# Earlier start of the first projection strip: warm-up matmuls on the PE, a split last modulation load, and a separate buffer for the first two modulated tiles

A Trainium2 kernel in raw Bass, reviewed for correctness before it was run.

## The reference

~~~python
import jax, jax.numpy as jnp
from jax import lax
import numpy as np
D_MODEL = 2048
BATCH = 1
SEQ = 256
DEPTH = 1
N_MIXERS = 2
EPS = 1e-6
ML_HEADS = 8
ML_DQK = 128
ML_DV = 256
ML_CHUNK = 64
GATE_CAP = 15.0
SW_HEADS = 32
SW_KV_HEADS = 4
SW_HEAD_DIM = 64
SW_WINDOW = 128
SW_BLOCK = 128
D_FF = 5632
CONV_WIDTH = 3
kernel_name = "hybrid_mlstm_swa_convffn_adaln"
def rms_norm(x, eps=EPS):
    xf = x.astype(jnp.float32)
    return (xf * lax.rsqrt(jnp.mean(xf * xf, axis=-1, keepdims=True) + eps)).astype(x.dtype)
def modulation(c, w_mod, b_mod):
    m = jax.nn.silu(c) @ w_mod + b_mod
    return jnp.split(m[:, None, :], 6, axis=-1)
def mlstm_mixer(h, w_in, gate_bias, h_norm, w_out):
    B, S, _ = h.shape
    H, dk, dv, L = ML_HEADS, ML_DQK, ML_DV, ML_CHUNK
    f32 = jnp.float32
    proj = h @ w_in
    q, k, v, o, g = jnp.split(proj, [H * dk, 2 * H * dk, 2 * H * dk + H * dv, 2 * H * dk + 2 * H * dv], axis=-1)
    g = g.astype(f32) + gate_bias.astype(f32)
    g = GATE_CAP * jnp.tanh(g / GATE_CAP)
    i_pre = g[..., :H]
    log_f = jax.nn.log_sigmoid(g[..., H:])
    q = q.reshape(B, S, H, dk).astype(f32)
    k = k.reshape(B, S, H, dk).astype(f32) * (dk ** -0.5)
    v = v.reshape(B, S, H, dv).astype(f32)
    NC = S // L
    def chunks(t):
        t = t.reshape(B, NC, L, H, *t.shape[3:])
        return jnp.moveaxis(t, (1, 3), (0, 2))
    causal = jnp.tril(jnp.ones((L, L), dtype=bool))
    def step(carry, xs):
        C, n, m = carry
        qc, kc, vc, ic, fc = xs
        b = jnp.cumsum(fc, axis=-1)
        dmat = jnp.where(causal, b[..., :, None] - b[..., None, :] + ic[..., None, :], -jnp.inf)
        m_inter = b + m[..., None]
        m_t = jnp.maximum(m_inter, jnp.max(dmat, axis=-1))
        w_inter = jnp.exp(m_inter - m_t)
        p = jnp.exp(dmat - m_t[..., None]) * jnp.einsum('bhtd,bhsd->bhts', qc, kc)
        num = w_inter[..., None] * jnp.einsum('bhtd,bhdv->bhtv', qc, C) + jnp.einsum('bhts,bhsv->bhtv', p, vc)
        den = w_inter * jnp.einsum('bhtd,bhd->bht', qc, n) + jnp.sum(p, axis=-1)
        h_c = num / jnp.maximum(jnp.abs(den), jnp.exp(-m_t))[..., None]
        total = b[..., -1]
        g_s = total[..., None] - b + ic
        m_new = jnp.maximum(total + m, jnp.max(g_s, axis=-1))
        w_s = jnp.exp(g_s - m_new[..., None])
        decay = jnp.exp(total + m - m_new)
        C_new = decay[..., None, None] * C + jnp.einsum('bhs,bhsd,bhsv->bhdv', w_s, kc, vc)
        n_new = decay[..., None] * n + jnp.einsum('bhs,bhsd->bhd', w_s, kc)
        return (C_new, n_new, m_new), h_c
    init = (jnp.zeros((B, H, dk, dv), f32), jnp.zeros((B, H, dk), f32), jnp.zeros((B, H), f32))
    _, hs = lax.scan(step, init, (chunks(q), chunks(k), chunks(v), chunks(i_pre), chunks(log_f)))
    hs = jnp.moveaxis(hs, (0, 2), (1, 3)).reshape(B, S, H, dv)
    hs = rms_norm(hs) * h_norm.astype(f32).reshape(H, dv)
    out = jax.nn.sigmoid(o.astype(f32)) * hs.reshape(B, S, H * dv)
    return out.astype(h.dtype) @ w_out
def swa_mixer(h, w_qkv, q_norm, k_norm, sinks, w_out):
    B, S, _ = h.shape
    Hq, Hk, hd, BLK = SW_HEADS, SW_KV_HEADS, SW_HEAD_DIM, SW_BLOCK
    G = Hq // Hk
    f32 = jnp.float32
    qkv = h @ w_qkv
    q, k, v = jnp.split(qkv, [Hq * hd, Hq * hd + Hk * hd], axis=-1)
    q = rms_norm(q.reshape(B, S, Hk, G, hd)) * q_norm
    k = rms_norm(k.reshape(B, S, Hk, hd)) * k_norm
    v = v.reshape(B, S, Hk, hd)
    NB = S // BLK
    q_blocks = q.reshape(B, NB, BLK, Hk, G, hd).swapaxes(0, 1)
    def band(t):
        tp = jnp.pad(t, ((0, 0), (BLK, 0), (0, 0), (0, 0)))
        tb = tp.reshape(B, NB + 1, BLK, Hk, hd)
        return jnp.concatenate([tb[:, :-1], tb[:, 1:]], axis=2).swapaxes(0, 1)
    r = jnp.arange(2 * BLK)
    i = jnp.arange(BLK)
    rel = BLK + i[:, None] - r[None, :]
    band_mask = (rel >= 0) & (rel < SW_WINDOW)
    scale = hd ** -0.5
    sink_logits = sinks.astype(f32).reshape(Hk, G)[None, :, :, None, None]
    def block_attn(args):
        j, qb, kb, vb = args
        valid = band_mask & (r[None, :] + j * BLK >= BLK)
        s = jnp.einsum('bikgd,brkd->bkgir', qb.astype(f32), kb.astype(f32)) * scale
        s = jnp.where(valid, s, -jnp.inf)
        sink = jnp.broadcast_to(sink_logits, s.shape[:-1] + (1,))
        p = jax.nn.softmax(jnp.concatenate([s, sink], axis=-1), axis=-1)[..., :-1]
        return jnp.einsum('bkgir,brkd->bikgd', p, vb.astype(f32)).astype(qb.dtype)
    out = lax.map(block_attn, (jnp.arange(NB), q_blocks, band(k), band(v)))
    out = out.swapaxes(0, 1).reshape(B, S, Hq * hd)
    return out @ w_out
def conv_ffn(h, w_up, conv_w, conv_b, w_down):
    S = h.shape[1]
    u = h @ w_up
    up = jnp.pad(u, ((0, 0), (CONV_WIDTH - 1, 0), (0, 0)))
    u = sum(up[:, j:j + S] * conv_w[j] for j in range(CONV_WIDTH)) + conv_b
    gate, val = jnp.split(u, 2, axis=-1)
    return (jax.nn.silu(gate) * val) @ w_down
def setup_inputs(seed: int = 0) -> dict:
    key = jax.random.key(seed)
    ks = jax.random.split(key, 24)
    D, F = D_MODEL, D_FF
    H = ML_HEADS
    ml_in = 2 * H * ML_DQK + 2 * H * ML_DV + 2 * H
    sw_in = (SW_HEADS + 2 * SW_KV_HEADS) * SW_HEAD_DIM
    def nrm(k, shape, scale):
        return jax.random.normal(k, shape, jnp.float32) * scale
    f_bias = jnp.linspace(3.0, 6.0, H, dtype=jnp.float32)
    gate_bias = jnp.concatenate([nrm(ks[4], (H,), 0.1), f_bias + nrm(ks[5], (H,), 0.1)])
    return {
        "x": nrm(ks[0], (BATCH, SEQ, D), 1.0),
        "c": nrm(ks[1], (BATCH, D), 1.0),
        "l0_w_mod": nrm(ks[2], (D, 6 * D), 0.5 * D ** -0.5),
        "l0_b_mod": nrm(ks[3], (6 * D,), 0.01),
        "l0_w_in": nrm(ks[6], (D, ml_in), D ** -0.5),
        "l0_gate_bias": gate_bias,
        "l0_h_norm": 1.0 + nrm(ks[7], (H * ML_DV,), 0.02),
        "l0_w_out": nrm(ks[8], (H * ML_DV, D), (H * ML_DV) ** -0.5),
        "l0_w_up": nrm(ks[9], (D, 2 * F), D ** -0.5),
        "l0_conv_w": nrm(ks[10], (CONV_WIDTH, 2 * F), CONV_WIDTH ** -0.5),
        "l0_conv_b": nrm(ks[11], (2 * F,), 0.01),
        "l0_w_down": nrm(ks[12], (F, D), F ** -0.5),
        "l1_w_mod": nrm(ks[13], (D, 6 * D), 0.5 * D ** -0.5),
        "l1_b_mod": nrm(ks[14], (6 * D,), 0.01),
        "l1_w_qkv": nrm(ks[15], (D, sw_in), D ** -0.5),
        "l1_q_norm": 1.0 + nrm(ks[16], (SW_HEAD_DIM,), 0.02),
        "l1_k_norm": 1.0 + nrm(ks[17], (SW_HEAD_DIM,), 0.02),
        "l1_sinks": nrm(ks[18], (SW_HEADS,), 1.0),
        "l1_w_out": nrm(ks[19], (SW_HEADS * SW_HEAD_DIM, D), (SW_HEADS * SW_HEAD_DIM) ** -0.5),
        "l1_w_up": nrm(ks[20], (D, 2 * F), D ** -0.5),
        "l1_conv_w": nrm(ks[21], (CONV_WIDTH, 2 * F), CONV_WIDTH ** -0.5),
        "l1_conv_b": nrm(ks[22], (2 * F,), 0.01),
        "l1_w_down": nrm(ks[23], (F, D), F ** -0.5),
    }
def reference(x, c, l0_w_mod, l0_b_mod, l0_w_in, l0_gate_bias, l0_h_norm, l0_w_out, l0_w_up, l0_conv_w, l0_conv_b, l0_w_down, l1_w_mod, l1_b_mod, l1_w_qkv, l1_q_norm, l1_k_norm, l1_sinks, l1_w_out, l1_w_up, l1_conv_w, l1_conv_b, l1_w_down):
    mod_params = [(l0_w_mod, l0_b_mod), (l1_w_mod, l1_b_mod)]
    ffn_params = [(l0_w_up, l0_conv_w, l0_conv_b, l0_w_down), (l1_w_up, l1_conv_w, l1_conv_b, l1_w_down)]
    for layer in range(DEPTH):
        sh1, sc1, g1, sh2, sc2, g2 = modulation(c, *mod_params[layer])
        hm = rms_norm(x) * (1.0 + sc1) + sh1
        if layer % N_MIXERS == 0:
            y = mlstm_mixer(hm, l0_w_in, l0_gate_bias, l0_h_norm, l0_w_out)
        else:
            y = swa_mixer(hm, l1_w_qkv, l1_q_norm, l1_k_norm, l1_sinks, l1_w_out)
        x = x + g1 * y
        hf = rms_norm(x) * (1.0 + sc2) + sh2
        x = x + g2 * conv_ffn(hf, *ffn_params[layer])
    return x
_drawn_inputs = setup_inputs
def setup_inputs(seed=0):
    import zlib
    import numpy as np
    out = dict(_drawn_inputs(seed))
    spreads = {}
    factors = {'l0_b_mod': 4.938, 'l0_h_norm': 78.974, 'l0_conv_b': 87.613}
    for name, (base, spread) in spreads.items():
        noise = np.random.default_rng([zlib.crc32(name.encode()), seed]).standard_normal(out[name].shape)
        drawn = base * np.exp(spread * noise) if base else spread * noise
        out[name] = __import__('jax').numpy.asarray(drawn.astype(out[name].dtype))
    for name, factor in factors.items():
        out[name] = (out[name] * factor).astype(out[name].dtype)
    return out
~~~

## The kernel before

This version passed the check below.

Parts that the change does not touch are left out, as marked.

~~~python
import concourse.bass as bass
from concourse import mybir
from contextlib import ExitStack
def hybrid_mlstm_convffn_adaln_kernel(nc, x_d, c_d, w_mod, b_mod, w_in, gate_bias, h_norm, w_out,
                                      w_up, conv_w, conv_b, w_down, out_d):
    f32 = mybir.dt.float32
    f32r = mybir.dt.float32r
    ALU = mybir.AluOpType
    ACT = mybir.ActivationFunctionType
    ds = bass.ds
    P = 128
    SEQ, D = x_d.shape[1], x_d.shape[2]
    TB = SEQ // P
    KT = D // P
    H = gate_bias.shape[0] // 2
    DV = h_norm.shape[0] // H
    DK = (w_in.shape[1] - 2 * H * DV - 2 * H) // (2 * H)
    F = w_down.shape[0]
    FT = F // P
    COL_K, COL_V, COL_O, COL_G = H * DK, 2 * H * DK, 2 * H * DK + H * DV, 2 * H * DK + 2 * H * DV
    EPS, GATE_CAP = 1e-6, 15.0
    QUARTER = 512
    UNIT = D
    HALF = UNIT // 2
    assert (TB, KT, DK, DV, H) == (2, 16, 128, 256, 8) and FT == 44
    K_FIRST = 6
    PAIRS = (K_FIRST // 2, (KT - K_FIRST) // 2)
    PASS = ([("V", j) for j in range(4)] + [("O", j) for j in range(4)]
# ... lines 29 to 31 left out
    STRIPS = len(PASS[0])
    V_PASS1 = STRIPS * PAIRS[0]
    V_VO = V_PASS1 + 4 * PAIRS[1]
    V_OUT = V_PASS1 + STRIPS * PAIRS[1]
    STRIP_COL = {"K": COL_K, "Q": 0, "V": COL_V, "O": COL_O}
    U_OUT = V_OUT // 2
    CHUNKS = [16, 16, 12]
# ... lines 39 to 43 left out
    N_UNITS = u
    F_TILE = [0, 16, 32]
    OUT_ORDER = [(0, 0), (0, 1), (0, 2), (1, 0), (1, 1), (1, 2), (0, 3), (1, 3)] \
# ... lines 47 to 49 left out
    MOD_ORDER = [C_SC1, C_SH1, C_G1, C_SC2, C_SH2, C_G2]
    M0_COLS, M1_COLS = K_FIRST * P, (KT - K_FIRST) * P
    MODS_ALONE = 2 * KT
    MOD_SLOT = [V_PASS1 + p for p in (5, 7, 8, 10, 12, 13, 15, 17, 18)] \
# ... lines 54 to 57 left out
    MOD_WIDE = 2 * KT
    WIDE_LOADS = KT // 4
    V_SIX, K_THREE = 48, 6
    MOD_USES = K_THREE // 2 + (MOD_WIDE - K_THREE + 1) // 3
    MOD_LOAD = [V_PASS1 + 5, V_PASS1 + 6] + [max(V_PASS1 + 6, p + 11) for p in MOD_SLOT[:K_THREE]] \
# ... lines 63 to 65 left out
    E_SCORES, E_PV, E_HT, E_HEAD = 6, 10, 14, 5
    E_GATE = 19
    GATES_AT = [V_PASS1 + 7 + n for n in range(KT // 2)]
    ROW_KB = (96, 97, 98, 99, 100, 102, 111, 112)
    KQ_TURN = [PAIRS[1] * (s + 1) + 1 for s in range(4)]
    KQ_COPY = [r + 2 for r in KQ_TURN]
    with ExitStack() as ctx:
        def sem(name):
            return ctx.enter_context(nc.semaphore(name))
        KB = 1024
        BASE = (nc.sbuf_base + 63) // 64 * 64
# ... lines 77 to 102 left out
        V_END = 168 * KB + 4 * H * TB * (DV + 1)
# ... lines 104 to 107 left out
        rstd_diag = place("rstd_diag", [P, TB, P], 193 * KB)
        tail = V_END + 16 * KB
        c_rows = place("c_rows", [KT, P], 96 * KB)
        hn_rows = place("hn_rows", [KT, P], 96 * KB + 512)
# ... lines 112 to 120 left out
        th = place("th", [G_ROWS, SEQ], 114 * KB)
        e_row = place("e_row", [H, SEQ], 113 * KB)
        neg_lf = place("neg_lf", [H, SEQ], 115 * KB)
        neg_b = place("neg_b", [H, SEQ], 116 * KB)
        a_row = place("a_row", [H, SEQ], 117 * KB)
        neg_m = place("neg_m", [H, SEQ], 118 * KB)
        em_row = place("em_row", [H, SEQ], 119 * KB)
        y_acc = place("y_acc", [P, TB, D], 184 * KB)
        conv_gate = place("conv_gate", [P, 2, SEQ], 80 * KB)
        conv_val = place("conv_val", [P, 2, SEQ], 82 * KB)
        act_full = place("act_full", [P, 2, SEQ], 84 * KB)
        up_sum = place("up_sum", [P, 2, SEQ], 86 * KB)
        ident = place("ident", [P, P], tail)
        ones = place("ones", [P, P], tail + 512)
        wg = place("wg", [P, 4, 4, 4 * H], tail + 2 * KB, f32r)
        wg_raw = place("wg_raw", [P, KT, 2 * H], tail + 5 * KB)
        m_row = place("m_row", [H, SEQ], tail + 5 * KB)
        ones_row = place("ones_row", [H, SEQ], tail + 4 * KB)
        y_tmp = place("y_tmp", [P, TB, QUARTER], tail + 2 * KB)
        cT = place("cT", [P, KT], tail + 6144)
        hnT = place("hnT", [P, KT], tail + 6208)
        cvT = place("cvT", [P, 4 * 2 * FT], tail + 6272)
        scale_p = place("scale_p", [P, KT], tail + 7680)
        shift_p = place("shift_p", [P, KT], tail + 7744)
        small = place("small", [P, 14, TB], tail + 7808)
        (ss, ms, rstd, den_sq, h_ss, h_ms, minus_half) = (small[:, n, :] for n in range(7))
        gate_b, gate_b15 = small[0:G_ROWS, 11, 0:1], small[0:G_ROWS, 12, 0:1]
        h_scale = small[:, 13, :]
        ps = ctx.enter_context(nc.psum_tensor("ps", [P, 8, 512], f32))
        m_rows_d = nc.dram_tensor("m_rows", [H, SEQ], f32, kind="Internal").ap()
        c_in, hn_in, cv_in, gb_in = sem("c_in"), sem("hn_in"), sem("cv_in"), sem("gb_in")
        sp_began = sem("sp_began")
        x_in = [sem(f"x_in{t}") for t in range(TB)]
        wg_in = sem("wg_in")
        consts_made = sem("consts_made")
        pool_step = sem("pool_step")
        m0_in = [sem(f"m0_in{s}") for s in range(8)]
        m0_used, m0_summed = sem("m0_used"), sem("m0_summed")
        m1_in = [sem(f"m1_in{s}") for s in range(6)]
        m1_used = sem("m1_used")
        half_in = [sem(f"half_in{s}") for s in range(8)]
        raw_in = [sem(f"raw_in{s}") for s in range(4)]
        raw_done = sem("raw_done")
        w_hi_made = sem("w_hi_made")
        half_done = sem("half_done")
        evac0, seeded, evac1 = sem("evac0"), sem("seeded"), sem("evac1")
        mod_in = [sem(f"mod_in{s}") for s in range(3)]
        wide_in = [sem(f"wide_in{s}") for s in range(2)]
        mod_done = sem("mod_done")
        acc_cleared = sem("acc_cleared")
        acc_first = [sem(f"acc_first{s}") for s in range(2)]
        acc_ready = [sem(f"acc_ready{s}") for s in range(2)]
        colsum_done = sem("colsum_done")
        silu_c = sem("silu_c")
        params_T = sem("params_T")
        params_made = sem("params_made")
        sc_made = sem("sc_made")
        sq_made = sem("sq_made")
# ... lines 179 to 184 left out
        y_last, z_made, diag_made, rstd_row, t_made = (sem("y_last"), sem("z_made"), sem("diag_made"),
                                                       sem("rstd_row"), sem("t_made"))
        hm_hi_made, hm_scaled, hm_made = sem("hm_hi_made"), sem("hm_scaled"), sem("hm_made")
        wg_hi_made, wg_made = sem("wg_hi_made"), sem("wg_made")
        kqT_ready, kqT_copied = sem("kqT_ready"), sem("kqT_copied")
# ... lines 190 to 215 left out
        SUM_BANK = (3, 0)
# ... lines 217 to 265 left out
        def _(sp):
            def load(use, src, shape_k, plus=0):
                if use < U_OUT + 3:
                    sp.wait_ge(raw_done, RAW0 + V_OUT - 6 + 2 * (use - U_OUT) + 2)
                else:
                    if use == U_OUT + 3:
                        sp.wait_ge(mod_done, 2 + MOD_WIDE)
# ... lines 273 to 276 left out
            def load_mod(m, tile, col, plus=0):
# ... lines 278 to 284 left out
                    sp.wait_ge(mod_done, k + 1)
                elif k == K_THREE + 2:
                    sp.wait_ge(raw_done, RAW0 + V_SIX)
                else:
                    sp.wait_ge(mod_done, 2 + k - 3 + 1)
                sp.sem_inc(sp_began, 1)
                sp.dma_start(dst, w_mod[mod_rows(tile), col:col + D]).then_inc(landed, 16)
            def wait_m0(i):
                added, summed = m0_added(i)
                sp.wait_ge(m0_used, added)
                sp.wait_ge(m0_summed, summed)
            def load_m0(i):
                n, rows = i // 8, 2 * (i % 8) * P
                if i >= 8:
                    wait_m0(i - 8)
                sp.dma_start(m0[:, i % 8, :].rearrange("p (j n) -> p j n", j=2),
                             w_mod[rows:rows + 2 * P, MOD_ORDER[n]:MOD_ORDER[n] + M0_COLS]
                             .rearrange("(j p) n -> p j n", p=P)).then_inc(m0_in[i % 8], 16)
            def load_m1(i):
                n, rows = i // KT, (i % KT) * P
                if i < 3:
                    sp.wait_ge(xn_made, TB)
                elif i < 6:
                    wait_m0((14, 14, 15)[i - 3])
                else:
                    sp.wait_ge(m1_used, i - 5)
                col = MOD_ORDER[n] + M0_COLS
                sp.dma_start(m1[i % 6][:], w_mod[rows:rows + P, col:col + M1_COLS])\
                  .then_inc(m1_in[i % 6], 16)
            def load_half(vh):
                n, m, kp = strip_of(vh)
                kind, j = PASS[n][m - n * STRIPS]
                col = STRIP_COL[kind] + QUARTER * j
                if vh < 8:
                    wait_m0((8, 9, 9, 10, 11, 11, 12, 13)[vh])
                elif vh < V_SIX + 6:
                    sp.wait_ge(raw_done, RAW0 + vh - 8 + 1)
                else:
                    sp.wait_ge(raw_done, RAW0 + vh - 6 + 1)
                sp.dma_start(raw_half(vh)
                             .rearrange("p (k n) -> p k n", k=2),
                             w_in[2 * kp * P:2 * (kp + 1) * P, col:col + QUARTER]
                             .rearrange("(k p) n -> p k n", p=P)).then_inc(half_in[vh % 8], 16)
            def load_due_mods(vh):
# ... lines 329 to 396 left out
            sp.wait_ge(out_stored, 16 * 4 * TB)
        @block.gpsimd
        def _(pool):
            pool.sem_inc(raw_done, RAW0)
            pool.sem_inc(mod_done, 2)
            pool.sem_inc(y_scaled, 4)
            pool.sem_inc(x_added, 2)
            pool.sem_inc(pair_done, 2)
            nc.gpsimd.memset(ident[:], 0.0).then_inc(pool_step, 1)
            pool.wait_ge(pool_step, 1)
            nc.gpsimd.affine_select(out=ident[:], in_=ident[:], compare_op=ALU.not_equal, fill=1.0,
                                    base=0, pattern=[[-1, P]], channel_multiplier=1)\
                     .then_inc(consts_made, 1)
            nc.gpsimd.memset(ones[:], 1.0).then_inc(consts_made, 1)
            nc.gpsimd.memset(ones_row[:], 1.0).then_inc(consts_made, 1)
            nc.gpsimd.memset(minus_half, -0.5).then_inc(consts_made, 1)
            def clear_acc(n):
                nc.gpsimd.memset(acc[:, n % 2, :], 0.0).then_inc(acc_cleared, 1)
                pool.wait_ge(acc_cleared, n + 1)
                col = MOD_ORDER[n]
                pool.dma_start(acc[0:1, n % 2, :], b_mod[col:col + D].rearrange("(a n) -> a n", a=1))\
                    .then_inc(acc_ready[n % 2], 16)
            pool.wait_ge(sq_made, TB)
            nc.gpsimd.tensor_scalar(ms, ss, 1.0 / D, EPS, ALU.mult, ALU.add).then_inc(ms_made, 1)
            pool.wait_ge(ms_made, 1)
            nc.gpsimd.tensor_tensor(rstd, ms, minus_half, ALU.pow).then_inc(rstd_made, 1)
            pool.wait_ge(colsum_done, 4)
            clear_acc(2)
            pool.wait_ge(colsum_done, 6)
            clear_acc(3)
            pool.dma_start(wg_raw[:], w_in[:, COL_G:COL_G + 2 * H].rearrange("(k p) n -> p k n", p=P))\
                .then_inc(wg_in, 16)
            pool.wait_ge(wg_in, 16)
            for n in range(4):
                for j in range(2):
                    src = wg_raw[:, 4 * n:4 * n + 4, j * H:(j + 1) * H]
                    hi = wg[:, n, j, :].rearrange("p (k h) -> p k h", h=H)
                    lo = wg[:, n, 2 + j, :].rearrange("p (k h) -> p k h", h=H)
                    nc.gpsimd.tensor_copy(hi, src).then_inc(wg_hi_made, 1)
                    pool.wait_ge(wg_hi_made, 2 * n + j + 1)
                    nc.gpsimd.tensor_tensor(lo, src, hi.bitcast(f32), ALU.subtract).then_inc(wg_made, 1)
            def mask(h):
                pool.wait_ge(exp_made, 2 * h + 2)
                own = weights[:].rearrange("p (b t) -> p b t", b=3)[:, 0:3:2, :]
                nc.gpsimd.affine_select(out=own, in_=own, compare_op=ALU.is_ge, fill=0.0, base=0,
                                        pattern=[[0, 2], [1, P]], channel_multiplier=-1)\
                         .then_inc(masked, 1)
            def head(h):
                pool.wait_ge(h_ms_made, 2 * h + 2)
                wait_from_1(pool, gated_made, 2 * h)
                nc.gpsimd.tensor_tensor(h_scale, h_ms, minus_half, ALU.pow).then_inc(h_scale_made, 1)
                pool.wait_ge(tanh_made, h + 1)
                nc.gpsimd.tensor_scalar(o_sig[:], o_sig[:], 0.5, 0.5, ALU.mult, ALU.add)\
                         .then_inc(sig_made, 1)
                if h + 1 < H:
                    mask(h + 1)
            nc.gpsimd.memset(v[:, :, :, DV], 1.0).then_inc(v_ones, 1)
            pool.wait_ge(m_made, 1)
            pool.dma_start(m_rows_d[:, :], m_row[:]).then_inc(m_out, 16)
# ... lines 456 to 465 left out
            def add_y(i):
                for t in range(TB):
                    pool.wait_ge(y_scaled, 4 + 2 * i + t + 1)
                    part = x[:, t, ds(i * QUARTER, QUARTER)]
                    nc.gpsimd.tensor_tensor(part, part, y_tmp[:, t, :], ALU.add).then_inc(x_added, 1)
            for t in range(TB):
                pool.wait_ge(x_in[t], 32)
            nc.gpsimd.memset(ss_quarter[:, :, 4], EPS).then_inc(eps_set, 1)
            with pool.Fori(0, 3) as i:
                add_y(i)
            pool.wait_ge(colsum_done, 10)
            clear_acc(5)
            pool.wait_ge(ss_summed, 1)
            nc.gpsimd.tensor_tensor(rstd, ms, minus_half, ALU.pow).then_inc(rstd_made, 1)
            for n, tiles in enumerate(CHUNKS):
                with pool.Fori(0, tiles // 2) as i:
                    for k in range(2):
# ... lines 483 to 486 left out
                        nc.gpsimd.tensor_tensor(act_full[:, k, :], conv_gate[:, k, :],
                                                conv_val[:, k, :], ALU.mult).then_inc(prod_made, 1)
                        pool.wait_ge(prod_made, 2 * i + pair + 1)
                        pool.wait_ge(act_hi_made, 2 * i + pair + 1)
# ... lines 491 to 494 left out
        def _(act):
# ... lines 496 to 526 left out
            def modulate_hi(n, first, last):
                for k in range(first, last):
                    nc.scalar.activation(hm_hi[:, k, :], xnT[:, k, :], ACT.Identity,
                                         bias=shift_p[:, k:k + 1], scale=scale_p[:, k:k + 1])\
                             .then_inc(hm_hi_made, 1)
            nc.scalar.preload_act_table(ACT.Silu)
            act.dma_start(hn_rows[:], h_norm.rearrange("(k p) -> k p", p=P)).then_inc(hn_in, 16)
# ... lines 534 to 541 left out
            act.wait_ge(params_T, 1)
            nc.scalar.activation(cT[:], ps[:, 0, 0:KT], ACT.Copy).then_inc(params_made, 1)
            for n in range(2):
                col = MOD_ORDER[n]
# ... lines 546 to 552 left out
            act.wait_ge(params_T, 2)
            nc.scalar.activation(hnT[:], ps[:, 1, 0:KT], ACT.Copy).then_inc(params_made, 1)
            act.wait_ge(params_T, 3)
            nc.scalar.activation(cvT[:], ps[:, 2, 0:4 * 2 * FT], ACT.Copy).then_inc(params_made, 1)
            copy_xT0()
            def scale_shift(n, count, src, out, plus_one):
# ... lines 559 to 567 left out
            def seed_strip(m):
                if m == STRIPS:
                    act.wait_ge(evac0, 2 * (STRIPS - 1))
                elif m == STRIPS + 1:
                    act.wait_ge(evac0, 2 * STRIPS)
                else:
                    act.wait_ge(evac1, 2 * (m - 1 - STRIPS))
                for b in range(2):
                    nc.scalar.activation(bank_heads(1, m, b), strip_sums(1, m)[b], ACT.Copy)\
# ... lines 577 to 625 left out
            act.wait_ge(sc_made, 2)
            act.wait_ge(xT_copied, K_FIRST // 2)
            for g in range(K_FIRST // 2):
                modulate_hi(0, 2 * g, 2 * g + 2)
# ... lines 630 to 645 left out
            for p in range(V_PASS1, V_VO):
# ... lines 647 to 657 left out
                gates(p - V_VO)
            def copy_g_bc(b, count, bank):
                act.wait_ge(g_summed, count)
                nc.scalar.activation(g_bc[:, b * QUARTER:(b + 1) * QUARTER], ps[:, bank, :],
# ... lines 662 to 717 left out
            def take_z(q):
# ... lines 719 to 721 left out
                for j in range(4):
                    k = 4 * q + j
                    nc.scalar.activation(xnT[:, k, :],
                                         ps[:, 2 + j // 2, (j % 2) * SEQ:(j % 2 + 1) * SEQ],
                                         ACT.Copy, scale=scale_p[:, k:k + 1]).then_inc(z_made, 1)
            for f in range(33):
                if f == 31:
# ... lines 729 to 748 left out
            for k in range(KT):
                act.wait_ge(t_made, k + 1)
                nc.scalar.activation(hm_hi[:, k, :], xnT[:, k, :], ACT.Identity,
                                     bias=shift_p[:, k:k + 1]).then_inc(hm_hi_made, 1)
            def take_y(n, q):
                if n:
# ... lines 755 to 814 left out
        def _(dve):
            def split_lo(v, plus=0):
                if v >= 2 * N_UNITS:
                    return
                dve.wait_ge(w_hi_made, v + 1 + plus)
                nc.vector.tensor_tensor(w_lo[:, v % 4, :], raw_half(v),
                                        w_hi[:, v % 4, :].bitcast(f32), ALU.subtract)\
                         .then_inc(raw_done, 1)
            def add_mod(m, tile, plus=0):
# ... lines 824 to 828 left out
                part = acc[:, chunk % 2, :]
                nc.vector.scalar_tensor_tensor(out=part, in0=src,
                                               scalar=cT[:, ds(tile, 1)], in1=part,
                                               op0=ALU.mult, op1=ALU.add).then_inc(mod_done, 1)
            def add_due_mods(p):
                for k in range(3 * KT):
                    if MOD_SLOT[k] == p:
                        add_mod(MODS_ALONE + k, k % KT)
            def add_m0(i):
                n, rt = i // 8, 2 * (i % 8)
                if rt == 0:
                    dve.wait_ge(acc_first[n], 16)
                dve.wait_ge(m0_in[i % 8], 16 * (n + 1))
                part = acc[:, n, 0:M0_COLS]
                for j in m0_adds(i):
                    wait_from_1(dve, m0_used, m0_added(i - 1)[0] + m0_adds(i).index(j))
                    nc.vector.scalar_tensor_tensor(out=part, in0=m0[:, i % 8, j * M0_COLS:(j + 1) * M0_COLS],
                                                   scalar=cT[:, rt + j:rt + j + 1], in1=part,
                                                   op0=ALU.mult, op1=ALU.add).then_inc(m0_used, 1)
            def add_m1(i):
                n = i // KT
                dve.wait_ge(m1_in[i % 6], 16 * (i // 6 + 1))
                wait_from_1(dve, m1_used, i)
                part = acc[:, n, M0_COLS:D]
                nc.vector.scalar_tensor_tensor(out=part, in0=m1[i % 6][:],
                                               scalar=cT[:, i % KT:i % KT + 1], in1=part,
                                               op0=ALU.mult, op1=ALU.add).then_inc(m1_used, 1)
            def modulate_lo(n, first, last):
                for k in range(first, last):
                    dve.wait_ge(hm_hi_made, n * KT + k + 1)
                    nc.vector.tensor_scalar(xnT[:, k, :], xnT[:, k, :], scale_p[:, k:k + 1],
                                            shift_p[:, k:k + 1], ALU.mult, ALU.add)\
                             .then_inc(hm_scaled, 1)
                    dve.wait_ge(hm_scaled, n * KT + k + 1)
                    nc.vector.tensor_tensor(hm_lo[:, k, :], xnT[:, k, :],
                                            hm_hi[:, k, :].bitcast(f32), ALU.subtract)\
                             .then_inc(hm_made, 1)
            for n in range(2):
                nc.vector.memset(acc[:, n, :], 0.0).then_inc(acc_cleared, 1)
            nc.vector.memset(gate_b15, 0.0).then_inc(gb_scaled, 1)
            dve.wait_ge(gb_in, 32)
            dve.wait_ge(gb_scaled, 1)
            for rows in (slice(0, H), slice(F_ROW0, G_ROWS)):
                nc.vector.tensor_scalar(gate_b15[rows, :], gate_b[rows, :], 1.0 / GATE_CAP, None, ALU.mult)\
                         .then_inc(gb_scaled, 1)
            dve.wait_ge(params_made, 1)
            for i in range(16):
                add_m0(i)
            split_lo(0)
            split_lo(1)
            dve.wait_ge(sc_made, 2)
            dve.wait_ge(xT_copied, K_FIRST // 2)
            for g in range(K_FIRST // 2):
                modulate_lo(0, 2 * g, 2 * g + 2)
                if g == 1:
                    split_lo(2)
            dve.wait_ge(xT_copied, KT // 2)
            for p in range(V_PASS1):
                split_lo(p + 3)
                if 1 <= p <= 2 * KT:
                    add_m1(p - 1)
                if p >= V_PASS1 - 2:
                    if p == V_PASS1 - 2:
                        dve.wait_ge(sc_made, 4)
                    k = K_FIRST + 2 * (p - (V_PASS1 - 2))
                    modulate_lo(0, k, k + 2)
            def gates(e):
                if e == -4:
                    dve.wait_ge(g_low, 1)
                    nc.vector.tensor_tensor(g_sum[:], g_sum[:], ps[0:G_ROWS, 2, SEQ:2 * SEQ], ALU.add)\
                             .then_inc(g_added, 1)
                    dve.wait_ge(g_added, 1)
                    nc.vector.tensor_tensor(g_sum[:], g_sum[:], ps[0:G_ROWS, 2, 0:SEQ], ALU.add)\
                             .then_inc(g_added, 1)
                if e == -1:
                    dve.wait_ge(lf_made, 1)
                    dve.wait_ge(consts_made, 4)
                    nc.vector.tensor_tensor_scan(neg_b[:], ones_row[:], neg_lf[:], 0.0, ALU.mult,
                                                 ALU.add).then_inc(b_made, 1)
                    dve.wait_ge(b_made, 1)
                    nc.vector.scalar_tensor_tensor(out=a_row[:], in0=th[0:H, :], scalar=GATE_CAP,
                                                   in1=neg_b[:], op0=ALU.mult, op1=ALU.add)\
                             .then_inc(a_made, 1)
                    dve.wait_ge(a_made, 1)
# ... lines 913 to 924 left out
            def attend(e):
                h = head_at(e, E_SCORES + 2)
                if h is not None:
# ... lines 928 to 930 left out
                    nc.vector.scalar_tensor_tensor(out=probs[:], in0=ps[:, 1, 0:SEQ + P],
                                                   scalar=float(DK) ** -0.5, in1=weights[:],
                                                   op0=ALU.mult, op1=ALU.mult).then_inc(probs_made, 1)
                h = head_at(e, E_PV + 2)
                if h is not None:
# ... lines 936 to 977 left out
            def finish(q):
                part = slice(q * QUARTER, (q + 1) * QUARTER)
                dve.wait_ge(g_copied, 8)
                for t in range(TB):
# ... lines 982 to 988 left out
                    nc.vector.tensor_tensor(y_tmp[:, t, :], ps[:, 2 * (q % 2) + t, :], g_bc[:, part],
                                            ALU.mult).then_inc(y_scaled, 1)
                    dve.wait_ge(y_scaled, 4 + 2 * (4 + q) + t + 1)
                    nc.vector.tensor_tensor(x[:, t, part], x[:, t, part], y_tmp[:, t, :], ALU.add)\
# ... lines 993 to 1024 left out
            def shift_lo(k):
                dve.wait_ge(hm_hi_made, KT + k + 1)
                nc.vector.scalar_tensor_tensor(out=hm_lo[:, k, :], in0=xnT[:, k, :],
                                               scalar=shift_p[:, k:k + 1], in1=hm_hi[:, k, :].bitcast(f32),
                                               op0=ALU.add, op1=ALU.subtract).then_inc(hm_made, 1)
            dve.wait_ge(rstd_row, 1)
            dve.wait_ge(sc_made, 6)
# ... lines 1032 to 1038 left out
            def add_g2(tile, plus):
# ... lines 1040 to 1042 left out
                nc.vector.scalar_tensor_tensor(out=acc[:, 1, :], in0=mod_raw[:, 0, :],
                                               scalar=cT[:, ds(tile + plus, 1)], in1=acc[:, 1, :],
                                               op0=ALU.mult, op1=ALU.add).then_inc(mod_done, 1)
            for n, tiles in enumerate(CHUNKS):
                with dve.Fori(0, tiles // 2) as i:
# ... lines 1048 to 1086 left out
        def _(pe):
# ... lines 1088 to 1097 left out
            def up_unit(u, w, plus=0):
# ... lines 1099 to 1112 left out
                last.then_inc(half_done, 1)
            def b_half(u, half, banks, group, groups, act_hi3, act_lo3, clear=True):
                v = 2 * u + half
                pe.wait_ge(raw_done, RAW0 + v + 1)
                for j in range(2):
# ... lines 1118 to 1121 left out
                    for t in range(TB):
                        out = ps[:, banks + t, :]
                        s_hi = act_hi3[:, k, t * P:(t + 1) * P]
                        s_lo = act_lo3[:, k, t * P:(t + 1) * P]
                        mm(out, s_hi, hi, start=first, stop=False, skip_group_check=True)
                        mm(out, s_hi, lo, start=False, stop=False, skip_group_check=True)
                        last = mm(out, s_lo, hi, start=False, stop=final, skip_group_check=True)
                last.then_inc(half_done, 1)
            def last_unit(u, banks, k0, act_hi3, act_lo3):
                pe.wait_ge(raw_done, RAW0 + 2 * u + 2)
                for t in range(TB):
                    out = ps[:, banks + t, :]
                    for j in range(4):
# ... lines 1135 to 1137 left out
                        s_lo = act_lo3[:, k0 + j, t * P:(t + 1) * P]
                        mm(out, s_hi, hi, start=False, stop=False, skip_group_check=True)
                        mm(out, s_hi, lo, start=False, stop=False, skip_group_check=True)
                        last = mm(out, s_lo, hi, start=False, stop=(j == 3), skip_group_check=True)
                        if t and j % 2:
                            last.then_inc(half_done, 1)
                    if t == 0:
                        last.then_inc(y_last, 1)
            def in_half(vh):
                n, m, kp = strip_of(vh)
                bank = strip_banks(m)
                first, final = (0, 2 * PAIRS[0] - 1) if n == 0 else (2 * PAIRS[0], KT - 1)
                if 2 * kp == first and m >= 2:
                    if n == 0:
                        pe.wait_ge(evac0, 2 * (m - 1))
                    else:
                        pe.wait_ge(seeded, 2 * (m - STRIPS + 1))
                if m % STRIPS == 0:
                    pe.wait_ge(hm_made, 2 * kp + 2)
                pe.wait_ge(raw_done, RAW0 + vh + 1)
                for i in range(2):
                    k = 2 * kp + i
                    hi = w_hi[:, vh % 4, i * QUARTER:(i + 1) * QUARTER]
                    lo = w_lo[:, vh % 4, i * QUARTER:(i + 1) * QUARTER]
                    for t in range(TB):
                        out = ps[:, bank + t, :]
                        s_hi = hm_hi[:, k, t * P:(t + 1) * P]
                        s_lo = hm_lo[:, k, t * P:(t + 1) * P]
                        mm(out, s_hi, hi, start=(k == 0), stop=False, skip_group_check=True)
                        mm(out, s_hi, lo, start=False, stop=False, skip_group_check=True)
                        last = mm(out, s_lo, hi, start=False, stop=(k == final),
                                  skip_group_check=True)
                last.then_inc(half_done, 1)
            def transpose_kq(s):
                kind, j = PASS[1][s]
                pe.wait_ge(evac1, 2 * s + 2)
                wait_from_1(pe, kqT_copied, 2 * s)
                for i in range(4):
                    f = (H if kind == "Q" else 0) + 4 * j + i
                    for t in range(TB):
                        c0 = (i % 2) * SEQ + t * P
                        last = nc.tensor.transpose(ps[:, i // 2, c0:c0 + P], kq_rows[:, f, t, :],
                                                   ident[:])
                last.then_inc(kqT_ready, 1)
            def column_sums(n, bank, first, last_k, start=True):
                for k in range(first, last_k):
                    last = mm(ps[:, bank, k:k + 1], acc[:, n % 2, k * P:(k + 1) * P],
                              ones[:, 0:1], start=start, stop=True, skip_group_check=not start)
                last.then_inc(colsum_done, 1)
            def gate_row(n, b, bank):
                mm(ps[:, bank, :], ones[:], acc[:, n % 2, b * QUARTER:(b + 1) * QUARTER],
                   start=True, stop=True).then_inc(g_summed, 1)
            def transpose_x0():
                pe.wait_ge(xn_made, TB)
                for g in range(KT // 2):
                    wait_from_1(pe, xT_copied, g - 3)
                    for j in range(2):
                        for t in range(TB):
                            k = 2 * g + j
                            last = nc.tensor.transpose(
                                ps[:, 4 + g % 4, j * SEQ + t * P:j * SEQ + (t + 1) * P],
                                xn0[:, t, k * P:(k + 1) * P], ident[:])
                    last.then_inc(xT_ready, 1)
            pe.wait_ge(consts_made, 4)
            pe.wait_ge(silu_c, 1)
            nc.tensor.transpose(ps[:, 0, 0:KT], c_rows[:], ident[0:KT, 0:KT]).then_inc(params_T, 1)
            pe.wait_ge(hn_in, 16)
            nc.tensor.transpose(ps[:, 1, 0:KT], hn_rows[:], ident[0:KT, 0:KT]).then_inc(params_T, 1)
            pe.wait_ge(cv_in, 32)
            for j in range(4):
                last = nc.tensor.transpose(ps[:, 2, j * 2 * FT:(j + 1) * 2 * FT], cv_rows[:, j, :],
                                           ident[0:2 * FT, 0:2 * FT])
            last.then_inc(params_T, 1)
            def sum_m0(i):
                n, rt = i // 8, 2 * (i % 8)
                pe.wait_ge(m0_in[i % 8], 16 * (n + 1))
                for k in range(K_FIRST):
                    last = mm(ps[:, SUM_BANK[n], k:k + 1], m0[:, i % 8, k * P:(k + 1) * P],
                              cT[:, rt:rt + 1], start=(rt == 0 and k == 0), stop=False,
                              skip_group_check=True)
                last.then_inc(m0_summed, 1)
            pe.wait_ge(params_made, 1)
            sum_m0(0)
            sum_m0(2)
            transpose_x0()
            for n in range(2):
                for i in range(8 * n + (0 if n else 4), 8 * n + 8, 2):
                    sum_m0(i)
                pe.wait_ge(m0_used, m0_added(8 * n + 7)[0])
                column_sums(n, SUM_BANK[n], 0, K_FIRST, start=False)
            def gate_sums(k0):
                if k0 == 0:
                    pe.wait_ge(wg_made, 8)
                    pe.wait_ge(hm_made, KT)
                    pe.wait_ge(params_made, 3)
                for k in range(k0, k0 + 2):
                    c0 = k // 4 * 4 * F_ROW0 + k % 4 * H
                    both = hm[:, k, :, :].rearrange("p a t -> p (a t)")
                    last = mm(ps[0:2 * F_ROW0 + G_ROWS, 2, :],
                              wg_cols[:, c0:c0 + 2 * F_ROW0 + G_ROWS], both,
                              start=(k == 0), stop=(k == KT - 1))
                if k0 == KT - 2:
                    last.then_inc(g_ready, 1)
            wg_cols = wg[:].rearrange("p n a c -> p (n a c)")
            for p in range(V_PASS1):
                in_half(p)
                for n, at in ((0, 24), (1, V_PASS1 - 3)):
                    if p == at:
                        pe.wait_ge(m1_used, KT * (n + 1))
                        pe.wait_ge(sc_made, 2)
                        column_sums(n, SUM_BANK[n], K_FIRST, K_FIRST + 5)
                    elif p == at + 1:
                        column_sums(n, SUM_BANK[n], K_FIRST + 5, KT)
            for p in range(V_PASS1, V_VO):
                in_half(p)
# ... lines 1253 to 1328 left out
            for r in range(16):
                q, g = OUT_ORDER[r]
                if g == 0:
                    if q < 2:
                        pe.wait_ge(evac1, 2 * (STRIPS - 1 + q))
                    else:
                        pe.wait_ge(y_scaled, 4 + 2 * (q - 1))
# ... lines 1336 to 1361 left out
            def first_up_units(u):
                pe.wait_ge(raw_done, RAW0 + 2 * u + 3)
                for k in range(KT):
                    pe.wait_ge(hm_made, KT + k + 1)
                    if k == KT // 2:
                        pe.wait_ge(raw_done, RAW0 + 2 * u + 4)
# ... lines 1368 to 1403 left out
_INS = ["x", "c", "l0_w_mod", "l0_b_mod", "l0_w_in", "l0_gate_bias", "l0_h_norm", "l0_w_out",
        "l0_w_up", "l0_conv_w", "l0_conv_b", "l0_w_down"]
def kernel(**inputs):
# ... lines 1407 to 1412 left out
    for name in _INS:
        a = _np.ascontiguousarray(inputs[name])
        arrays[f"in_{name}_dram"] = a
        args.append(nc.dram_tensor(f"in_{name}_dram", a.shape, _mybir.dt.from_np(a.dtype),
                                   kind="ExternalInput").ap())
    shape = inputs["x"].shape
    args.append(nc.dram_tensor("out_0_dram", shape, _mybir.dt.float32, kind="ExternalOutput").ap())
# ... lines 1420 to 1423 left out
~~~

## The change

The change shortens the path to the first projection matmuls. Dummy fp32 matmuls on a constant tile fill the PE's waiting time between the modulation sums, so that its clock stays up. The last modulation load is split into two DMAs so that its first half can be added sooner. The first two k tiles are modulated into their own buffer without waiting for the ScalarE copy, and the PE waits for each k tile instead of for a pair.

~~~diff
--- before.py
+++ after.py
@@ -132,8 +132,10 @@
         up_sum = place("up_sum", [P, 2, SEQ], 86 * KB)
         ident = place("ident", [P, P], tail)
         ones = place("ones", [P, P], tail + 512)
         wg = place("wg", [P, 4, 4, 4 * H], tail + 2 * KB, f32r)
+        hm_first = place("hm_first", [P, 2, SEQ], tail + 2 * KB)
+        still = place("still", [P, 2 * P], tail + 4 * KB + 512)
         wg_raw = place("wg_raw", [P, KT, 2 * H], tail + 5 * KB)
         m_row = place("m_row", [H, SEQ], tail + 5 * KB)
         ones_row = place("ones_row", [H, SEQ], tail + 4 * KB)
         y_tmp = place("y_tmp", [P, TB, QUARTER], tail + 2 * KB)
@@ -152,10 +154,12 @@
         sp_began = sem("sp_began")
         x_in = [sem(f"x_in{t}") for t in range(TB)]
         wg_in = sem("wg_in")
         consts_made = sem("consts_made")
+        still_made = sem("still_made")
         pool_step = sem("pool_step")
         m0_in = [sem(f"m0_in{s}") for s in range(8)]
+        m0_last = sem("m0_last")
         m0_used, m0_summed = sem("m0_used"), sem("m0_summed")
         m1_in = [sem(f"m1_in{s}") for s in range(6)]
         m1_used = sem("m1_used")
         half_in = [sem(f"half_in{s}") for s in range(8)]
@@ -296,8 +300,15 @@
             def load_m0(i):
                 n, rows = i // 8, 2 * (i % 8) * P
                 if i >= 8:
                     wait_m0(i - 8)
+                if i == 15:
+                    for j in range(2):
+                        sp.dma_start(m0[:, i % 8, j * M0_COLS:(j + 1) * M0_COLS],
+                                     w_mod[rows + j * P:rows + (j + 1) * P,
+                                           MOD_ORDER[n]:MOD_ORDER[n] + M0_COLS])\
+                          .then_inc(m0_last if j else m0_in[i % 8], 16)
+                    return
                 sp.dma_start(m0[:, i % 8, :].rearrange("p (j n) -> p j n", j=2),
                              w_mod[rows:rows + 2 * P, MOD_ORDER[n]:MOD_ORDER[n] + M0_COLS]
                              .rearrange("(j p) n -> p j n", p=P)).then_inc(m0_in[i % 8], 16)
             def load_m1(i):
@@ -409,8 +420,9 @@
                      .then_inc(consts_made, 1)
             nc.gpsimd.memset(ones[:], 1.0).then_inc(consts_made, 1)
             nc.gpsimd.memset(ones_row[:], 1.0).then_inc(consts_made, 1)
             nc.gpsimd.memset(minus_half, -0.5).then_inc(consts_made, 1)
+            nc.gpsimd.memset(still[:], 1.0).then_inc(still_made, 1)
             def clear_acc(n):
                 nc.gpsimd.memset(acc[:, n % 2, :], 0.0).then_inc(acc_cleared, 1)
                 pool.wait_ge(acc_cleared, n + 1)
                 col = MOD_ORDER[n]
@@ -840,8 +852,10 @@
                     dve.wait_ge(acc_first[n], 16)
                 dve.wait_ge(m0_in[i % 8], 16 * (n + 1))
                 part = acc[:, n, 0:M0_COLS]
                 for j in m0_adds(i):
+                    if i == 15 and j == 1:
+                        dve.wait_ge(m0_last, 16)
                     wait_from_1(dve, m0_used, m0_added(i - 1)[0] + m0_adds(i).index(j))
                     nc.vector.scalar_tensor_tensor(out=part, in0=m0[:, i % 8, j * M0_COLS:(j + 1) * M0_COLS],
                                                    scalar=cT[:, rt + j:rt + j + 1], in1=part,
                                                    op0=ALU.mult, op1=ALU.add).then_inc(m0_used, 1)
@@ -877,12 +891,18 @@
             split_lo(0)
             split_lo(1)
             dve.wait_ge(sc_made, 2)
             dve.wait_ge(xT_copied, K_FIRST // 2)
-            for g in range(K_FIRST // 2):
-                modulate_lo(0, 2 * g, 2 * g + 2)
-                if g == 1:
-                    split_lo(2)
+            for k in range(2):
+                nc.vector.tensor_scalar(hm_first[:, k, :], xnT[:, k, :], scale_p[:, k:k + 1],
+                                        shift_p[:, k:k + 1], ALU.mult, ALU.add).then_inc(hm_scaled, 1)
+                dve.wait_ge(hm_scaled, k + 1)
+                dve.wait_ge(hm_hi_made, k + 1)
+                nc.vector.tensor_tensor(hm_lo[:, k, :], hm_first[:, k, :], hm_hi[:, k, :].bitcast(f32),
+                                        ALU.subtract).then_inc(hm_made, 1)
+            modulate_lo(0, 2, 4)
+            split_lo(2)
+            modulate_lo(0, 4, K_FIRST)
             dve.wait_ge(xT_copied, KT // 2)
             for p in range(V_PASS1):
                 split_lo(p + 3)
                 if 1 <= p <= 2 * KT:
@@ -1151,13 +1171,13 @@
                     if n == 0:
                         pe.wait_ge(evac0, 2 * (m - 1))
                     else:
                         pe.wait_ge(seeded, 2 * (m - STRIPS + 1))
-                if m % STRIPS == 0:
-                    pe.wait_ge(hm_made, 2 * kp + 2)
                 pe.wait_ge(raw_done, RAW0 + vh + 1)
                 for i in range(2):
                     k = 2 * kp + i
+                    if m % STRIPS == 0:
+                        pe.wait_ge(hm_made, k + 1)
                     hi = w_hi[:, vh % 4, i * QUARTER:(i + 1) * QUARTER]
                     lo = w_lo[:, vh % 4, i * QUARTER:(i + 1) * QUARTER]
                     for t in range(TB):
                         out = ps[:, bank + t, :]
@@ -1197,11 +1217,16 @@
                             last = nc.tensor.transpose(
                                 ps[:, 4 + g % 4, j * SEQ + t * P:j * SEQ + (t + 1) * P],
                                 xn0[:, t, k * P:(k + 1) * P], ident[:])
                     last.then_inc(xT_ready, 1)
+            def keep_clock(n, bank):
+                for _ in range(n):
+                    mm(ps[:, bank, 0:2 * P], still[:, 0:P], still[:], start=True, stop=True)
             pe.wait_ge(consts_made, 4)
             pe.wait_ge(silu_c, 1)
             nc.tensor.transpose(ps[:, 0, 0:KT], c_rows[:], ident[0:KT, 0:KT]).then_inc(params_T, 1)
+            pe.wait_ge(still_made, 1)
+            keep_clock(6, 7)
             pe.wait_ge(hn_in, 16)
             nc.tensor.transpose(ps[:, 1, 0:KT], hn_rows[:], ident[0:KT, 0:KT]).then_inc(params_T, 1)
             pe.wait_ge(cv_in, 32)
             for j in range(4):
@@ -1217,15 +1242,20 @@
                               skip_group_check=True)
                 last.then_inc(m0_summed, 1)
             pe.wait_ge(params_made, 1)
             sum_m0(0)
+            keep_clock(4, 7)
             sum_m0(2)
+            keep_clock(4, 7)
             transpose_x0()
+            pe.wait_ge(params_made, 3)
             for n in range(2):
                 for i in range(8 * n + (0 if n else 4), 8 * n + 8, 2):
                     sum_m0(i)
+                    keep_clock(2 if i == 14 else 4, 2)
                 pe.wait_ge(m0_used, m0_added(8 * n + 7)[0])
                 column_sums(n, SUM_BANK[n], 0, K_FIRST, start=False)
+            keep_clock(2, 2)
             def gate_sums(k0):
                 if k0 == 0:
                     pe.wait_ge(wg_made, 8)
                     pe.wait_ge(hm_made, KT)
~~~

## The check

The check is the build for the chip, then a run in the instruction-level simulator with its race detector on. The run must end, and the outputs must be finite and agree with the reference within bounds. The ways it can end:

A. it passes
B. a data race: two accesses to the same memory (SBUF, PSUM or DRAM) that nothing orders, a PSUM bank conflict among them
C. a semaphore race: a wait that different increments can meet, or an increment or clear that is not ordered with a wait and can change what the wait sees
D. deadlock or hang: instructions wait on each other for ever, whether the build finds the cycle, the simulator stops, or the run times out
E. NaN or inf turns up in an output or on the way
F. wrong values: finite, but they differ from the reference by more than the check allows
G. a read of memory that was never written or still holds another tile's data, or an access out of bounds
H. the build refuses the kernel: no space, an operand or instruction that the hardware rules do not allow, or a check of the builder such as low-precision accumulation
I. the chip stops the program with an error

## The review, before the run

**Split load.** For `i == 15`, the j=0 half brings `m0_in[7]` from 16 to 32 and the j=1 half brings `m0_last` to 16. DVE waits 32 before the loop and `m0_last` before j=1. The PE sums only even i, so it never reads this load. Slot reuse goes through `wait_m0`, which counts DVE adds made after both waits. Columns and rows match the old `(j p) n -> p j n`. Safe.

**First two tiles.** `hm_scaled`, `hm_hi_made` and `hm_made` keep one step per k, in order, so the later `modulate_lo(0, 2, 4)` counts still fit. `xnT[:, 0:2]` is no longer scaled in place. The visible consumers use `hm_hi`/`hm_lo`, and `take_z` rewrites `xnT` before the second norm. `hm_first` (tail+2..4 KB) shares bytes with `wg`. Pool writes `wg` only after `colsum_done` 6, which the PE reaches after matmuls that waited `hm_made`. Safe.

**`in_half`.** Each k waits `hm_made >= k+1`, and DVE raises it only after `hm_hi_made`. DVE issues the needed `split_lo` calls before these tiles, so swapping the waits makes no cycle. Before the first strip overwrites banks that ACT read for xT, `hm_hi_made` 1 stands behind the same ACT copies as 2 did.

**PSUM of `keep_clock`.** Bank 7 is written only before `transpose_x0`, by the PE itself, and nobody reads it then. Bank 2 was last read by the `cvT` copy. The new `pe.wait_ge(params_made, 3)` covers that copy. ACT makes it before the xT copies, so the wait cannot block. The open accumulations are in banks 3 and 0, so `start=True` in banks 7 and 2 clears nothing of theirs. An output of 256 fp32 columns fits one bank.

**`still`.** It is [128, 256] fp32, so 1 KB at tail+4.5..5.5 KB.
- Upper half: shared with `wg_raw` and `m_row` (both from tail+5 KB). Their writes come after `colsum_done` 6, and the last dummy matmul precedes the first strip. Ordered.
- Lower half: `ones_row` is [8, 256] fp32 at tail+4..5 KB. On partitions 0–7, `still` columns 0..127 are the same bytes as `ones_row` columns 128..255.

The writers are two Pool memsets: `memset(ones_row[:], 1.0)`, then `memset(minus_half, -0.5)`, then `memset(still[:], 1.0)`. There is no wait between them. `consts_made` and `still_made` are raised, but Pool waits for neither before the `still` memset.

The values agree (both 1.0), so the shared bytes still hold ones. The scan's read is ordered after `still_made` through the PE, ACT and DVE chain. Between the two memsets there is an unordered write after write on one engine.

Elsewhere the kernel guards exactly this case. DVE does `memset(gate_b15, 0.0).then_inc(gb_scaled, 1)` and then `dve.wait_ge(gb_scaled, 1)` before rewriting some of the same rows, although it reads other bytes (`gate_b`). Pool also waits `pool_step` between the `ident` memset and `affine_select`. The Trainium skill's GPSIMD Engine Reference says that completion does not hold back the next Pool instruction. On silicon each core keeps its own partitions in order, so no wrong data is expected. A detector that wants a semaphore between conflicting accesses of one engine would nevertheless report the pair. If it accepts program order for two writes, it would not report the pair.

**Numerics and build.** The modulation arithmetic is unchanged, the dummy results are discarded, and `still` is initialised before use. The new tiles stay inside the tail's old extent. Two more semaphores should fit.

Least trusted place: `still = place("still", [P, 2 * P], tail + 4 * KB + 512)` against `ones_row`. Placements in the lines left out could add another overlap in the tail.

Chances: A 42%, B 50%, C 1%, D 2%, E 1%, F 2%, G 1%, H 1%, I 0%.

Forecast: B

## The result

The version failed with a data race.

~~~text
RaceCondition: Single-core race (core 0)
WRITE(still_112) without proper synchronization with prior op WRITE(ones_row_115) which is Pool instruction #9, but this WRITE is only synchronized with Pool instructions through #5.
Prior Instruction I-979 :  PL Memset out=[dt.float32@ones_row_115_set:[[256, 8], [1, 256]]] mode=Const constant=1065353216  update:S[consts_made]++1
Current Instruction I-981 :  PL Memset out=[dt.float32@still_112_set:[[256, 128], [1, 256]]] mode=Const constant=1065353216  update:S[still_made]++1
~~~

## The repair

A later version passed the same check. Against the failing version:

~~~diff
--- before.py
+++ after.py
@@ -128,19 +128,19 @@
         y_acc = place("y_acc", [P, TB, D], 184 * KB)
         conv_gate = place("conv_gate", [P, 2, SEQ], 80 * KB)
         conv_val = place("conv_val", [P, 2, SEQ], 82 * KB)
         act_full = place("act_full", [P, 2, SEQ], 84 * KB)
         up_sum = place("up_sum", [P, 2, SEQ], 86 * KB)
         ident = place("ident", [P, P], tail)
         ones = place("ones", [P, P], tail + 512)
         wg = place("wg", [P, 4, 4, 4 * H], tail + 2 * KB, f32r)
         hm_first = place("hm_first", [P, 2, SEQ], tail + 2 * KB)
-        still = place("still", [P, 2 * P], tail + 4 * KB + 512)
+        still = place("still", [P, 2 * P], tail + KB)
         wg_raw = place("wg_raw", [P, KT, 2 * H], tail + 5 * KB)
         m_row = place("m_row", [H, SEQ], tail + 5 * KB)
         ones_row = place("ones_row", [H, SEQ], tail + 4 * KB)
         y_tmp = place("y_tmp", [P, TB, QUARTER], tail + 2 * KB)
         cT = place("cT", [P, KT], tail + 6144)
         hnT = place("hnT", [P, KT], tail + 6208)
         cvT = place("cvT", [P, 4 * 2 * FT], tail + 6272)
         scale_p = place("scale_p", [P, KT], tail + 7680)
         shift_p = place("shift_p", [P, KT], tail + 7744)
~~~

## Why

The new tile overlaps an old one. `still = place("still", [P, 2 * P], tail + 4 * KB + 512)` holds 256 fp32 columns, 1 KB per partition, so it covers tail+4.5 KB to tail+5.5 KB on all 128 partitions. `ones_row = place("ones_row", [H, SEQ], tail + 4 * KB)` also holds 256 fp32 columns and covers tail+4 KB to tail+5 KB on partitions 0 to 7. The common bytes are tail+4.5 KB to tail+5 KB on those eight partitions: columns 0..127 of `still` and columns 128..255 of `ones_row`.

Both tiles are filled by Pool. In code order `memset(ones_row[:], 1.0)` comes first, then `memset(minus_half, -0.5)`, then the new `memset(still[:], 1.0)`. The first raises `consts_made` and the last raises `still_made`, but Pool waits for neither in between. The only Pool wait before the `still` memset is `pool.wait_ge(pool_step, 1)`, which covers the `ident` memset.

The message says exactly this. I-979 is the `ones_row` memset and I-981 the `still` memset; I-980 falls between them, where the code has the `minus_half` memset. The later write is "only synchronized with Pool instructions through #5", while the earlier one is "#9". The detector does not take program order on Pool as ordering between two writes of the same bytes.

The repair changes one line: `still` moves to `tail + KB`. It now covers tail+1 KB to tail+2 KB. The preceding tile, `ones`, starts at tail+512 and is 512 bytes, so it ends at tail+1 KB. `wg` and `hm_first` start at tail+2 KB. Among the placements printed, nothing else lies there, and the repaired version passed. The two memsets now touch different bytes, so no ordering is needed between them. This removes the conflict itself; it does not merely hide it from the detector. The diff holds no unrelated line.

The move also ends the overlap of the upper half of `still` with `wg_raw` and `m_row`, both placed at tail+5 KB, and of the whole tile with `y_tmp`, which covers tail+2 KB to tail+6 KB. Whether those pairs were properly ordered is not shown, because the failing run gives one report alone and the repaired version no longer has the overlap.

The other parts of the change are unaltered in the version that passed: the split load with `m0_last`, `hm_first`, the per-k `hm_made` wait and the `keep_clock` calls. They were not the cause and needed no change to pass.

Keeping the old place and putting `pool.wait_ge(consts_made, 4)` before the `still` memset would also order the reported pair (not run).

## On a chip

This pair should do no harm on a chip: both memsets write the same constant, `constant=1065353216` (1.0), so the shared bytes hold 1.0 whichever write lands last. The Trainium skill's GPSIMD Engine Reference also gives partitions 0–15 to one core, which starts the next instruction after finishing its own share. This rests on the code, the tool message and that page; no chip run is shown.

## The review in hindsight

The forecast B was right, and the review named the pair that the tool reported. The deciding step was to work out the byte ranges of the tail: "On partitions 0–7, `still` columns 0..127 are the same bytes as `ones_row` columns 128..255." It then looked for a wait between the two Pool memsets, found none, and did not let the equal values close the question.

It also drew on how the kernel treats the same case elsewhere. The pair `memset(gate_b15, 0.0).then_inc(gb_scaled, 1)` and `dve.wait_ge(gb_scaled, 1)` guards one DVE write against a later DVE write of some of the same rows. That is a write-after-write guard on one engine, in a version that had passed, and it pointed to what the detector asks for.

The review left 42% for a pass in case program order was accepted for two writes; the run settled that it was not.

## What to carry to other kernels

When a change adds a tile at a hand-chosen offset, compute its byte range and partitions and compare them with every neighbour, including tiles that use only a few partitions. For each overlap, find the wait or explicit drain that orders the two accesses, even when one engine issues both. The race detector here reported two Pool memsets that write the same value, so equal data and program order on Pool do not excuse an overlap. If free bytes exist, moving the tile there removes that conflict; the tile's own readers still need their wait on its write.
